# A change to a kernel

A Trainium2 kernel in raw Bass. Each change is traced through the code before it is run; then its result is given, and at the end why.

## The inputs

From the reference program:

~~~python
D_MODEL = 1024
BATCH = 1
SEQ = 256
DEPTH = 2
CONV_CH = D_MODEL // 2
CONV_WIDTH = 31
DIFF_QK_DIM = 64
DIFF_V_DIM = 2 * DIFF_QK_DIM
DIFF_HEADS = D_MODEL // 256
MOBA_HEAD_DIM = 64
MOBA_HEADS = D_MODEL // 128
MOBA_BLOCK = 256
MOBA_TOPK = 3
MOBA_Q_CHUNK = 32
ATTN_Q_BLOCK = 128
D_FF = 4 * D_MODEL
ROPE_THETA = 10000.0
N_BRANCHES = 3
LN_EPS = 1e-5
NEG = -1e30
DEEPNORM_ALPHA = (2.0 * DEPTH) ** 0.25
DEEPNORM_BETA = (8.0 * DEPTH) ** -0.25
COLS_CONV = 2 * CONV_CH
COLS_DIFF_QK = 2 * DIFF_HEADS * DIFF_QK_DIM
COLS_DIFF_V = DIFF_HEADS * DIFF_V_DIM
COLS_MOBA = MOBA_HEADS * MOBA_HEAD_DIM
COLS_GATE = N_BRANCHES * D_MODEL
IN_COLS = COLS_CONV + 2 * COLS_DIFF_QK + COLS_DIFF_V + 3 * COLS_MOBA + COLS_GATE
DEPTH_2 = 1
N_HEADS = 8
HEAD_DIM = 64
ATTN_WIDTH = N_HEADS * HEAD_DIM
KV_RANK = 128
IDX_HEADS = 8
IDX_DIM = 64
TOPK_MAX = 256
Q_BLOCK = 128
CHUNK = 128
GMLP_GROUPS = 4
GMLP_GROUP_DIM = 128
GMLP_WIDTH = GMLP_GROUPS * GMLP_GROUP_DIM
NUM_BUCKETS = 32
def setup_inputs(seed=0):
    out = dict(first_inputs(seed))
    for name, value in second_inputs(seed + 1).items():
        if name != "x":
            out[name + "_2"] = value
    return out
def setup_inputs(seed=0):
    import zlib
    import numpy as np
    out = dict(_drawn_inputs(seed))
    spreads = {}
    factors = {'b_gate': 5.037,
     'conv_b': 4.14,
     'conv_ln_g': 10.295,
     'conv_ln_b': 4.185,
     'lam_q1': 5.681,
     'lam_k1': 2.8,
     'lam_q2': 3.899,
     'lam_k2': 5.542,
     'diff_subln_g': 4.717,
     'b_ff1': 3.237,
     'kv_norm_g_2': 64.0,
     'ln_v_g_2': 162.52,
     'ln_v_b_2': 63.808,
     'b_spatial_2': 143.972,
     'norm1_g_2': 3.248,
     'norm2_g_2': 16.386,
     'router_group_b_2': 20.917,
     'router_expert_b_2': 50.815,
     'final_norm_g_2': 200.0,
     'rel_bias_2': 5.256}
    for name, (base, spread) in spreads.items():
        noise = np.random.default_rng([zlib.crc32(name.encode()), seed]).standard_normal(out[name].shape)
        drawn = base * np.exp(spread * noise) if base else spread * noise
        out[name] = __import__('jax').numpy.asarray(drawn.astype(out[name].dtype))
    for name, factor in factors.items():
        out[name] = (out[name] * factor).astype(out[name].dtype)
    return out
~~~

## The kernel

This version passes the check below. Parts that the changes do not touch are left out, as marked.

~~~python
import math
from contextlib import ExitStack
import numpy as np
import concourse.bass as bass
from concourse import mybir
F32, F32R, I32 = mybir.dt.float32, mybir.dt.float32r, mybir.dt.int32
ALU, ACT, AX = mybir.AluOpType, mybir.ActivationFunctionType, mybir.AxisListType
P = 128
T = 256
TT = T // P
D = 1024
KC = D // P
BANK = 512
NEG = -1e30
LAYERS = 2
CONV_CH, CONV_W = 512, 31
CC = CONV_CH // P
PAD = CONV_W - 1
# ... lines 19 to 33 left out
RAW, SPLIT = 4, 2
RAW_CREDIT, SPLIT_CREDIT = RAW, SPLIT
X_CREDIT = 3
UCOLS = 2048
# ... lines 38 to 40 left out
def unit_cols(u):
    return 12 * P if U_BR <= u < U_WO else UCOLS
N_HEADS, KV_RANK, TOPK, EPS = 8, 128, 64, 1e-6
N_EXPERTS = 32
# ... lines 45 to 48 left out
W_QI, W_K, W_Q, W_V, W_U, W_GA, W_GB, W_PB, W_PA, W_OUT, W_R = 0, 2, 3, 5, 7, 9, 13, 17, 19, 21, 25
K_COLS = KV_RANK + 64 + 8
LOADS = {W_K: 2, W_R: 2}
# ... lines 52 to 59 stand in the diff
    return 48 if U_BR <= u % UNITS < U_WO else 16
def raw_count(u):
    return sum(raw_inc(v) for v in range(u % RAW, u + 1, RAW))
RAW_INCS = [raw_count(UNITS - RAW + s) for s in range(RAW)]
PARAMS, CONSTS, BCASTS = 6 * 16, 4 * 16, 6 * 16
def bc(ap, axis, n):
    a = ap.unsqueeze(axis)
    shape = list(a.shape)
    shape[axis] = n
    return a.broadcast_to(shape)
def build(nc, t, out):
    ctx = ExitStack()
    with ctx:
        def sb(name, shape, dt=F32):
            return ctx.enter_context(nc.sbuf_tensor(name, shape, dt))
        def sem(name):
            return ctx.enter_context(nc.semaphore(name))
        raw = sb("raw", [P, RAW, UCOLS])
        with ExitStack() as dense:
            w_hi = dense.enter_context(nc.sbuf_tensor("w_hi", [P, SPLIT, UCOLS], F32R))
            w_lo = dense.enter_context(nc.sbuf_tensor("w_lo", [P, SPLIT, UCOLS], F32R))
        w_exp = sb("w_exp", [P, 2 * SPLIT, UCOLS])
        xT_hi = sb("xT_hi", [P, KC, T], F32R)
        xT_lo = sb("xT_lo", [P, KC, T], F32R)
        br_hi = sb("br_hi", [P, 3, CC, T], F32R)
        br_lo = sb("br_lo", [P, 3, CC, T], F32R)
        h_hi = br_hi[:, 0].rearrange("p (s c) t -> p s c t", s=2)
        h_lo = br_lo[:, 0].rearrange("p (s c) t -> p s c t", s=2)
# ... lines 88 to 104 stand in the diff
        rot = sb("rot", [P, 4, TT, HD])
        prm_all = sb("prm_all", [P, LAYERS, C_ALL])
        prm = sb("prm", [P, C_ALL])
# ... lines 108 to 112 left out
        row_cw = E[0:CONV_W * CC].rearrange("p s i t -> p (s i t)")[:, 0:LAYERS * P].rearrange("p (l c) -> p l c", l=LAYERS)
# ... lines 114 to 125 left out
        ps = ctx.enter_context(nc.psum_tensor("ps", [P, 8, BANK], F32))
        ACC, PT_B, O_B, TB, UB = 0, 2, 3, 4, 5
        ln_y = gT[:, 0:8, :].rearrange("p (a c) t -> p a (c t)", a=TT)
        ln_junk = gT[:, 8:16, :].rearrange("p (a c) t -> p a (c t)", a=TT)
        hn = gT[:, 16:24, :].rearrange("p (a c) t -> p a (c t)", a=TT)
        gel_s = gT[:, 16:18, :].rearrange("p c t -> p (c t)")
        gel_x = gT[:, 18:20, :].rearrange("p c t -> p (c t)")
        w_uk = gT[:, 20:22, :].rearrange("p c t -> p (c t)")
        w_uv = gT[:, 22:24, :].rearrange("p c t -> p (c t)")
        w_ukT = lnb[:, 0, 0:512].rearrange("p (c r) -> p c r", c=4)
        q2T, qiT = qkT[:, 0], qkT[:, 1]
# ... lines 137 to 143 stand in the diff
        ki2 = pT[:, 256:512].rearrange("p (a i d) -> p a i d", a=TT, i=2)
        o_lat = hflat[:, 768:1024].rearrange("p (i q) -> p i q", i=2)
# ... lines 146 to 166 stand in the diff
        slot_ids, slot_id, w_slot, most = rot_f[:, 0:CAP], rot_f[:, CAP:CAP + 1], rot_f[:, CAP + 2:CAP + 4], rot_f[:, CAP + 4:CAP + 5]
# ... lines 168 to 174 stand in the diff
        wi = sb("wi", [P, TT, 8])
        bsT = sb("bsT", [P, 4])
        rb = sb("rb", [P, 36])
        wdesc = sb("wdesc", [P, 8])
        rtT = lnb[0:36, 1, 0:T]
# ... lines 180 to 182 left out
        member, pos = rt[:, 5], rt[:, 4]
        rowsT = lamv[0:32].rearrange("p a d -> p (a d)").rearrange("p (k t) -> p k t", k=2)
        z_row = nc.dram_tensor("z_row", (N_HEADS, 512), F32, kind="Internal").ap()
        z_dram = nc.dram_tensor("z_dram", (N_HEADS, P, 512), F32, kind="Internal")
        rows_dram = nc.dram_tensor("rows_dram", (N_EXPERTS, 2, T), F32, kind="Internal").ap()
# ... lines 188 to 199 left out
        rt_copied, rt_mm, rt_log, rt_in, rt_exp, comb_ready, rowsT_c, rows_stored = [sem(x) for x in (
            "rt_copied", "rt_mm", "rt_log", "rt_in", "rt_exp", "comb_ready", "rowsT_c", "rows_stored")]
        RT_BACK, RT_POS, RT_ROWS = 1, 2, 3
        bias_in = [sem(f"bias_in{q}") for q in range(2)]
        rows_in = [sem(f"rows_in{q}") for q in range(2)]
        slots_in, pos_ready, more_ready, h2_hid, h2_lod = [sem(x) for x in (
            "slots_in", "pos_ready", "more_ready", "h2_hid", "h2_lod")]
        duo_in = [sem(f"duo_in{s}") for s in range(RING)]
        duo_used, picked, gathered, gath_c, put_ready = [sem(x) for x in (
            "duo_used", "picked", "gathered", "gath_c", "put_ready")]
        th_done, g_out, he_ready, heT_done, heT_c, y_done = [sem(x) for x in (
            "th_done", "g_out", "he_ready", "heT_done", "heT_c", "y_done")]
        y_hid, y_lod, scattered = [[sem(f"{x}{h}") for h in range(2)] for x in ("y_hid", "y_lod", "scattered")]
        summed, shifted = sem("summed"), sem("shifted")
# ... lines 214 to 249 left out
        score = ps[:, 0:2, 0:T]
        value = ps[:, O_B, 0:P]
        moba_o = rope[:, 0:2, T:T + P]
# ... lines 253 to 272 stand in the diff
            return [(kind, s) for kind, s in order if 0 <= s < 8]
        def latent_task(w, half):
            slot = 2 * (w - X_S) + half
            return slot if 0 <= slot < 8 else None
        def latent_pe(pe, kind, s):
            a, p = s // 4, s % 4
            if kind == "transpose":
# ... lines 280 to 322 left out
        def latent_dve(dve, kind, s):
            a, p = s // 4, s % 4
            if kind == "output":
                dve.wait_ge(a2_hi, s + 1)
                nc.vector.tensor_tensor(br_lo[:, 0, p, a * P:(a + 1) * P], ps[:, TB, 0:P], br_hi[:, 0, p, a * P:(a + 1) * P].bitcast(F32), ALU.subtract).then_inc(a2_lo, 1)
        @block.sync
        def _(sp):
# ... lines 330 to 334 left out
            for l in range(LAYERS):
                base = l * UNITS
                for u in range(U_BR):
                    if (l, u) == (0, RAW):
                        for dst, src in ((row_cw, t["conv_w"].rearrange("l k o (c p) -> (k o c) l p", p=P)),
# ... lines 340 to 344 left out
                            sp.dma_start(dst, src).then_inc(prm_in, 16)
                        for dst, src in ((rot[:], t["c_rot"].rearrange("k (a p) d -> p k a d", p=P)), (mask[:], t["c_mask"]), (t5, t["c_t5"]), (relb, t["rel_bias_2"])):
                            sp.dma_start(dst, src).then_inc(const_in, 16)
                    load(base, u, unit3(raw, u % RAW, KC, 256), w_in[:, bass.ds(l * KC, KC), COLS_OF[u] * 256:(COLS_OF[u] + 1) * 256])
                    if u == 12:
                        sp.wait_ge(x_out, l * 8 + X_CREDIT)
                        sp.wait_ge(z_row_in, 16)
                        for i, name in enumerate(("ln1_g", "ln1_b", "b_ff2")):
                            sp.dma_start(lnb[:, i, :], t[name][bass.ds(l, 1), :].rearrange("o d -> (o d)").partition_broadcast(P)).then_inc(lnb1_in, 16)
                for c in range(KC):
                    u = U_BR + c
                    sp.wait_ge(split_done, base + u + 1)
                    for b in range(3):
                        sp.dma_start(unit3(raw, u % RAW, 12, P)[:, b * CC:(b + 1) * CC, :],
                                     w_br[b][:, bass.ds(l * CC, CC), c * P:(c + 1) * P]).then_inc(raw_in[u % RAW], 16)
# ... lines 360 to 368 left out
                sp.wait_ge(x_out, l * 8 + 4 + X_CREDIT)
                for i, name in enumerate(("ln2_g", "ln2_b")):
                    sp.dma_start(lnb[:, i, :], t[name][bass.ds(l, 1), :].rearrange("o d -> (o d)").partition_broadcast(P)).then_inc(lnb2_in, 16)
                with sp.Fori(0, FFJ // 2 - 1) as i:
                    for q in range(2):
                        u = U_FF + 3 + 2 * q
                        j = i * 2 + (2 + q)
                        sp.wait_ge(split_done, base + i * 4 + (u + 1))
                        sp.dma_start(unit3(raw, u % RAW, KC, 256), w_f1[:, bass.ds(l * KC, KC), bass.ds(j * 256, 256)]).then_inc(raw_in[u % RAW], 16)
                        sp.wait_ge(split_done, base + i * 4 + (u + 2))
                        sp.dma_start(unit3(raw, (u + 1) % RAW, 2, D), w_f2[:, bass.ds(l * (D_FF // P) + i * 4 + 2 * (1 + q), 2), :]).then_inc(raw_in[(u + 1) % RAW], 16)
                ff2(UNITS - 1, FFJ - 1)
            w2 = t["w_in_2"].rearrange("o (k p) n -> p (o k) n", p=P)
            def load2(w, src, k, n, at=0, m=None):
                m = n if m is None else m
                if at == 0:
                    sp.wait_ge(split_done, G2 + w + 1)
                u = G2 + w
                sp.dma_start(unit3(raw, u % RAW, k, n)[:, :, at:at + m], src).then_inc(raw_in[u % RAW], 16)
# ... lines 388 to 392 left out
                for j in range(n):
                    load2(w0 + j, w2[:, :, o + 256 * j:o + 256 * (j + 1)], KC, 256)
            for w0, name in ((W_PB, "w_proj_b_2"), (W_PA, "w_proj_a_2")):
# ... lines 396 to 436 stand in the diff
                with sp.Fori(0, ROUNDS - 1) as r:
                    moe_loads(r)
            for a in range(TT):
                sp.wait_ge(normed, 2 * TT + a + 1)
                sp.dma_start(out.rearrange("o (a p) d -> p (o a) d", p=P)[:, a, :], x_nat[:, a, :]).then_inc(stored, 16)
            sp.wait_ge(stored, 16 * TT)
        @block.gpsimd
        def _(pool):
            nc.gpsimd.memset(hpad[:, :, 0:PAD], 0.0).then_inc(setup_p, 1)
# ... lines 446 to 454 left out
            pool.dma_start(z_dram.ap(), bc(z_row, 1, P)).then_inc(z_stored, 16)
            pool.wait_ge(x_out, LAYERS * 8 + X_CREDIT)
            pool.dma_start(lnb[:, 0, :], t["norm1_g_2"].rearrange("o d -> (o d)").partition_broadcast(P)).then_inc(late_in, 16)
# ... lines 458 to 470 left out
            def bias_load(s):
# ... lines 472 to 474 left out
                src = bass.AP(z_dram, 2 * p * P * 512 + 255 - a * P, [[511, P], [P * 512, 2], [1, P * (a + 1)]])
                pool.dma_start(bias_t[:, s % 2, :, 0:P * (a + 1)], src).then_inc(bias_in[s % 2], 16)
            bias_load(0)
            for s in range(8):
# ... lines 479 to 484 left out
                nc.gpsimd.tensor_tensor(b, b, bc(selm[:, s // 4, 0:nk], 1, 2), ALU.add).then_inc(bm_ready, 1)
            pool.wait_ge(ql_done, 4)
            pool.dma_start(lnb[:, 0, :], t["final_norm_g_2"].partition_broadcast(P)).then_inc(late_in, 16)
            pool.wait_ge(sp_out, TT)
            pool.dma_start(slot_ids, t["c_slots"].partition_broadcast(P)).then_inc(slots_in, 16)
            for i in range(2):
                pool.dma_start(slot_id[i * CAP:(i + 1) * CAP], t["c_slots"].rearrange("(s o) -> s o", o=1)).then_inc(slots_in, 16)
        @block.scalar
        def _(act):
# ... lines 494 to 505 left out
            for l in range(LAYERS):
# ... lines 507 to 528 left out
                for u in range(U_BR):
                    split_hi(u + 2)
                    bank = ps[:, UB + u % 3, :]
# ... lines 532 to 700 left out
            for w in range(W_PB):
# ... lines 702 to 706 left out
                bank = ps[:, UB + w % 3, :]
# ... lines 708 to 721 left out
                elif w < W_GA:
# ... lines 723 to 726 left out
                    nc.scalar.activation(gel_x, bank, ACT.Copy, scale=0.5).then_inc(ev2, 1)
                    act.wait_ge(gel_poly, n + 1)
                    nc.scalar.activation(gel_s, gel_s, ACT.Tanh, scale=2.0 * GELU_C).then_inc(gel_th, 1)
                else:
                    g = 2 * (w - W_GA)
                    nc.scalar.activation(gT[:, g:g + 2, :], two, ACT.Tanh, scale=0.5).then_inc(ev2, 1)
# ... lines 733 to 750 left out
            for w in range(W_PB, W_OUT):
                hi2(G2 + w + 2, W_COLS.get(w + 2, UCOLS))
                if w >= W_PA:
                    j = w - W_PA
                    act.wait_ge(proj_a, j + 1)
                    nc.scalar.activation(xT_hi[:, 4 * j:4 * j + 4, :], gT[:, 4 * j:4 * j + 4, :], ACT.Copy, scale=0.5).then_inc(pm_hi, 1)
# ... lines 757 to 770 left out
            act.wait_ge(rt_mm, RT_ROWS)
            nc.scalar.activation(rowsT[:, 0], ps[0:32, 6, 0:T], ACT.Copy)
            nc.scalar.activation(rowsT[:, 1], ps[0:32, 6, T:2 * T], ACT.Copy, scale=0.5).then_inc(rowsT_c, 1)
# ... lines 774 to 803 stand in the diff
                with act.Fori(0, ROUNDS - 1) as r:
                    moe_round(r)
            square_sums(x_nat, 2, (3, 3))
        @block.vector
        def _(dve):
# ... lines 809 to 823 left out
            def split(base, u, n=UCOLS, i=None):
                turn = (base + u) if i is None else (base + i + u)
                dve.wait_ge(hi_done, turn + 1)
                nc.vector.tensor_tensor(w_lo[:, u % SPLIT, 0:n], raw[:, u % RAW, 0:n], w_hi[:, u % SPLIT, 0:n].bitcast(F32), ALU.subtract).then_inc(split_done, 1)
            dve.sem_inc(split_done, RAW_CREDIT)
            split(0, 0)
            for l in range(LAYERS):
# ... lines 831 to 835 left out
                def make_xT(k):
                    for b in range(4):
                        dve.wait_ge(xT_hid, l * 8 + k * 4 + b + 1)
                        nc.vector.tensor_tensor(xT_lo[:, 2 * b:2 * b + 2, :], ps[:, ACC + b, :].rearrange("p (c t) -> p c t", c=2),
                                                xT_hi[:, 2 * b:2 * b + 2, :].bitcast(F32), ALU.subtract).then_inc(xT_lod, 1)
                def layer_norm(k, u):
# ... lines 842 to 848 left out
                    for a in range(TT):
# ... lines 850 to 856 left out
                        nc.vector.tensor_scalar(mv[:, a, 0:1], ln_sum[:, a, 0:1], ln_sum[:, a, 1:2], -1.0 / D, ALU.add, ALU.mult).then_inc(ln_mean, 1)
# ... lines 858 to 869 left out
                for u in range(U_BR):
# ... lines 871 to 910 left out
                    if u in U_QK:
# ... lines 912 to 924 left out
                        nc.vector.tensor_tensor(r2[:, :, :, half:HD], x[:, :, :, 0:half], bc(rot[:, q + 1, :, half:HD], 2, 4), ALU.mult).then_inc(rotated, 1)
                        dve.wait_ge(rotated, l * 8 + n + 1)
                        nc.vector.tensor_tensor(rope[:, n % 2, :], rope[:, n % 2, :], rope[:, 2, :], ALU.add).then_inc(roped, 1)
                    for n in range(conv_taps(u), conv_taps(u + 1)):
                        k, c = conv[n]
                        w = prm[:, C_CW + k * CC + c:C_CW + k * CC + c + 1]
                        if k == 0:
                            nc.vector.tensor_scalar(cv[:, c, :], hpad[:, c, 0:T], w, prm[:, C_CB + c:C_CB + c + 1], ALU.mult, ALU.add).then_inc(conv_link, 1)
                        else:
                            dve.wait_ge(conv_link, l * len(conv) + n - 1)
                            nc.vector.scalar_tensor_tensor(out=cv[:, c, :], in0=hpad[:, c, k:k + T], scalar=w, in1=cv[:, c, :], op0=ALU.mult, op1=ALU.add).then_inc(conv_link, 1)
                    if u == 21:
                        dve.wait_ge(csum_done, l * 2 + 1)
                        nc.vector.scalar_tensor_tensor(out=cv[:], in0=bc(ps[:, TB, T:2 * T], 1, CC), scalar=-1.0 / CONV_CH, in1=cv[:], op0=ALU.mult, op1=ALU.add).then_inc(c_dev, 1)
                    if u == 22:
# ... lines 940 to 946 stand in the diff
                        v, y, z = (rope[:, 0, 0:T], rope[:, 1, 0:T], rope[:, 2, 0:T])
                        link(nc.vector.tensor_scalar(v, ps[:, TB, T:2 * T], 1.0 / CONV_CH, LN_EPS, ALU.mult, ALU.add))
                        nc.vector.tensor_tensor(heads, heads, bc(gsub[:, l, :], 1, 8), ALU.mult).then_inc(o_normed, 1)
                        rsqrt_seed(v, y)
                        rsqrt_step(v, y, z)
                    if u == 24:
                        rsqrt_step(v, y, z)
                        rsqrt_step(v, y, z)
                        nc.vector.tensor_tensor(cv[:], cv[:], bc(y, 1, CC), ALU.mult).then_inc(c_norm, 1)
                    if u == 26:
                        dve.wait_ge(c_tanh, l + 1)
                        nc.vector.scalar_tensor_tensor(out=cv[:], in0=hpad[:, :, PAD:], scalar=1.0, in1=cv[:], op0=ALU.add, op1=ALU.mult).then_inc(c_silu, 1)
                    for s in (u - 14,) + ((TASKS - 2, TASKS - 1) if u == U_BR - 1 else ()):
                        if 8 <= s < TASKS:
                            a, h = s % 2, (s % 8) // 2
                            dve.wait_ge(pv_copied, l * TASKS + s + 1)
                            nc.vector.tensor_tensor(br_lo[:, 2, h, a * P:(a + 1) * P], moba_o[:, s % 2, :],
                                                    br_hi[:, 2, h, a * P:(a + 1) * P].bitcast(F32), ALU.subtract).then_inc(moba_lo, 1)
                    if 24 <= u < 28:
                        h = u - 24
                        dve.wait_ge(oT_hid, l * 4 + h + 1)
                        nc.vector.tensor_tensor(br_lo[:, 1, h, :], ps[:, TB, 0:T], br_hi[:, 1, h, :].bitcast(F32), ALU.subtract).then_inc(oT_lod, 1)
                    if u == 27:
                        dve.wait_ge(c_hi, l + 1)
                        nc.vector.tensor_tensor(br_lo[:, 0], cv[:], br_hi[:, 0].bitcast(F32), ALU.subtract).then_inc(c_lo, 1)
                def mixed_lo(c):
                    dve.wait_ge(m_hi, l * KC + c + 1)
                    nc.vector.scalar_tensor_tensor(out=xT_lo[:, c, :], in0=mix[:, c % 2, 0, :], scalar=0.5, in1=xT_hi[:, c, :].bitcast(F32), op0=ALU.mult, op1=ALU.subtract).then_inc(m_lo, 1)
# ... lines 975 to 998 left out
                def square(j, j0):
# ... lines 1000 to 1002 left out
                    nc.vector.tensor_tensor(ff_s[:, j0, :], ff_r[:, j0, :], ff_r[:, j0, :], ALU.mult).then_inc(ff_sq, 1)
# ... lines 1004 to 1218 left out
            nc.vector.tensor_tensor(ge, gl, over(col[0], 4), ALU.subtract).then_inc(rt_in, 1)
# ... lines 1220 to 1234 left out
            nc.vector.tensor_tensor(es, es, over(col[0], 8), ALU.subtract).then_inc(rt_in, 1)
# ... lines 1236 to 1259 left out
            for a in range(TT):
                last = nc.vector.tensor_tensor(comb[:, a].rearrange("p (g e) -> p g e", g=4), bc(oh[:, a], 2, 8), bc(o1[:, a], 1, 4), ALU.mult)
            last.then_inc(comb_ready, 1)
            dve.wait_ge(rt_mm, RT_POS)
            then(nc.vector.scalar_tensor_tensor(out=pos, in0=ps[:, 7, 0:64].rearrange("p (a e) -> p a e", a=TT), scalar=1e4, in1=member, op0=ALU.add, op1=ALU.mult))
            then(nc.vector.tensor_reduce(most, ps[:, 7, 64:96], AX.X, ALU.max))
            nc.vector.tensor_scalar(pos, pos, -1e4, None, ALU.add).then_inc(pos_ready, 1)
            nc.vector.tensor_scalar(more[:], most[0:1], float(CAP), None, ALU.is_gt).then_inc(more_ready, 1)
# ... lines 1268 to 1316 stand in the diff
                    moe_round(r)
            nc.vector.memset(nw[:, 2, 7:8], 0.0).then_inc(x_out, 1)
            rms_rows(2, x_nat, lnb[:, 0, :])
        @block.tensor
        def _(pe):
# ... lines 1322 to 1360 left out
            for l in range(LAYERS):
# ... lines 1362 to 1372 left out
                def scores(s):
# ... lines 1374 to 1376 left out
                    kind, c, a = 2 * (s // 8), (s % 8) // 2, s % 2
# ... lines 1378 to 1649 left out
            for k, x in enumerate((pos, comb)):
                for a in range(TT):
                    last = nc.tensor.transpose(ps[0:32, 6, k * T + a * P:k * T + (a + 1) * P], x[:, a, :], ident[:])
# ... lines 1653 to 1722 stand in the diff
            with pe.If(pe.value_load(more[0:1, 0:1]) > 0):
                with pe.Fori(0, ROUNDS - 1) as r:
                    moe_round(r)
_OUT = ((1, T, D), "float32")
def constants():
# ... lines 1728 to 1738 left out
    t5 = (np.arange(32)[:, None] == bucket[None, :]) & (n >= 0)[None, :]
# ... lines 1740 to 1757 left out
~~~

## The check

Each version is built for the chip and then run in the instruction-level simulator with its race detector on. The run must end, and the outputs must be finite and agree with the reference within bounds. A version can fail by a data race, a semaphore race, a deadlock, NaN or inf, wrong values, a read of memory that it has not written, or a refusal by the build. The simulator fills memory that was never written with NaN and refuses most reads of bytes that still belong to an earlier tile. The race detector takes semaphore waits and drains, with what follows from them, as order. Queue order serves between TensorE's matmuls and transposes, except in the row-tile case below; on another engine it does not order a compute instruction's write after an earlier compute instruction's read, whatever the distance. It also counts as data races, when nothing orders them, two engines on one PSUM bank and 32-partition quadrant, reads included; two matmuls from different row tiles of one tiling mode into one bank and quadrant; and two Pool instructions in which different Q7 cores both read or both write the same 16 partitions, the cores being counted from each operand's start partition. A wait on an engine's compute instruction covers its earlier compute instructions. Most reads of SBUF or PSUM bytes last written under another tensor's name are refused, padding included.

## Change 1, to the kernel above

~~~diff
--- before.py
+++ after.py
@@ -52,8 +52,10 @@
 W_COLS = {W_K: KC * K_COLS, W_R: KC * 36}
 CAP = 64
 PAIRS, ROUNDS = N_EXPERTS // 2, T // CAP
-DUOS, RING = 3 * PAIRS, 6
+QUADS = PAIRS // 2
+DUOS, RING, RING_R = 3 * PAIRS, 7, 6
 XG_B, GU_B, Y_BANKS = 4, 5, (6, 7)
+GATHER_BANKS = (4, 7, 4, 7)
 PROJ_BANKS = ((5, 6), (7, 4))
 X_IX, X_TOP, X_QL, X_LNV, X_SP, X_YB, X_S = 4, 6, 8, 8, 10, 11, 11
 def raw_inc(u):
@@ -88,17 +90,19 @@
         x_nat = sb("x_nat", [P, TT, D])
         lnb = sb("lnb", [P, 3, D])
         gT = sb("gT", [P, 24, T])
-        cv = sb("cv", [P, CC, T])
-        hpad = sb("hpad", [P, CC, PAD + T])
-        rope = sb("rope", [P, 3, 512])
+        cvh = sb("cvh", [P, CC * (PAD + 2 * T)])
+        cv = cvh[:, 0:CC * T].rearrange("p (c t) -> p c t", c=CC)
+        hpad = cvh[:, CC * T:].rearrange("p (c t) -> p c t", c=CC)
+        ro = sb("ro", [P, 5 * 512])
+        rope = ro[:, 0:3 * 512].rearrange("p (a b) -> p a b", a=3)
+        o_nat = ro[:, 3 * 512:].rearrange("p (s h d) -> p s h d", s=TT, h=4)
         E = sb("E", [P, 2, 2, T])
         pT = sb("pT", [P, 512])
-        o_nat = sb("o_nat", [P, TT, 4, P])
         qkT = sb("qkT", [P, 4, 4, T])
         vv = sb("vv", [P, 2, TT, 512])
-        mix = rope[:].rearrange("p a b -> p (a b)").rearrange("p (s b t) -> p s b t", s=2, b=3)
+        mix = ro[:, 0:3 * 512].rearrange("p (s b t) -> p s b t", s=2, b=3)
         ff_r = E[:].rearrange("p s i t -> p s (i t)")
-        ff_s = o_nat[:].rearrange("p s h d -> p s (h d)")
+        ff_s = ro[:, 3 * 512:].rearrange("p (s c) -> p s c", s=2)
         ident = sb("ident", [P, P])
         ones = sb("ones", [P, P])
         mask = sb("mask", [P, P])
@@ -137,7 +141,7 @@
         q_latT = qkT[:, 2:4].rearrange("p a c t -> p (a c) t")
         E2 = qkT[:, 0:2].rearrange("p a (b i) t -> p (a b) i t", i=2)
         ug, vg = vv[:, 0], vv[:, 1]
-        hflat = hpad[:].rearrange("p c t -> p (c t)")
+        hflat = cvh[:, CC * T:]
         ckv = hflat[:, 0:256].rearrange("p (a r) -> p a r", a=TT)
         ckvT = hflat[:, 256:512]
         kiT = hflat[:, 512:768]
@@ -146,21 +150,25 @@
         idx = rope[:, 0, :].rearrange("p (a k) -> p a k", a=TT)
         rel = rope[:, 1:3, :].rearrange("p s (i k) -> p s i k", i=2)
         selm = cv[:, 0:2, :]
-        bias_t = o_nat[:].rearrange("p s h d -> p s (h d)").rearrange("p s (i k) -> p s i k", i=2)
+        bias_t = ro[:, 3 * 512:].rearrange("p (s i k) -> p s i k", s=2, i=2)
         ws_nat = lamv[:].rearrange("p a d -> p (a d)").rearrange("p (g j) -> p g j", g=4)
         wsT = rot[:].rearrange("p k a d -> p (k a d)").rearrange("p (g i) -> p g i", g=4)
         kvg = gsub[:, 0, :]
         lnv_g, lnv_b = lnb[:, 2, 0:512], lnb[:, 2, 512:1024]
         h2_hi, h2_lo = [x[:, 0:2].rearrange("p a c t -> p a (c t)") for x in (br_hi, br_lo)]
-        xg = gT[:, 16:24, :].rearrange("p c t -> p (c t)").rearrange("p (q c s) -> p q c s", q=2, c=KC)
-        picks = xT_hi[:, 0:TT, :].rearrange("p a (q e s) -> p a q e s", q=2, e=2)
+        def xg_chunk(quad, k):
+            if quad % 2 == 0:
+                return gT[:, 16 + k, :]
+            return lnb[:, 1 + k // 4, (k % 4) * T:(k % 4 + 1) * T]
+        picks = xT_hi[:, 0:4, :].rearrange("p (a q) (e s) -> p a q e s", a=TT, e=4)
         place = [xT_lo[:, q, :].rearrange("p (a t) -> p a t", a=TT) for q in range(2)]
-        y_hi, y_lo = [[x[:, 2 + 2 * h:4 + 2 * h, :].rearrange("p c t -> p (c t)") for h in range(2)] for x in (xT_hi, xT_lo)]
+        y_hi, y_lo = [[x[:, 4 + 2 * h:6 + 2 * h, :].rearrange("p c t -> p (c t)") for h in range(2)] for x in (xT_hi, xT_lo)]
         heT = gT[:, 4, :].rearrange("p (c s) -> p c s", c=2)
         duos = [[qkT[:, 0:2].rearrange("p a c t -> p (a c t)"), qkT[:, 2:4].rearrange("p a c t -> p (a c t)")],
                 [vv[:].rearrange("p i a c -> p (i a c)"), gT[:, 8:16, :].rearrange("p c t -> p (c t)")],
                 [raw[:, 2, :], raw[:, 3, :]], [raw[:, 0, :], raw[:, 1, :]],
-                [w_exp[:, 0, :], w_exp[:, 1, :]], [w_exp[:, 2, :], w_exp[:, 3, :]]]
+                [w_exp[:, 0, :], w_exp[:, 1, :]], [w_exp[:, 2, :], w_exp[:, 3, :]],
+                [cvh[:, 0:UCOLS], ro[:, 0:UCOLS]]]
         slot_rows = E[:]
         eg, he = gT[:, 0:2, :], gT[:, 2:4, :]
         rot_f = rot[:].rearrange("p k a d -> p (k a d)")
@@ -168,7 +176,7 @@
         later = pT[:, 0:P]
         placed = pT[:].rearrange("p (q t) -> p q t", q=2)
         more = sb("more", [1, 1], I32)
-        t5 = o_nat[0:32].rearrange("p s h d -> p (s h d)")[:, 0:512]
+        t5 = ro[0:32, 3 * 512:4 * 512]
         relb = lnb[0:32, 2, 512:512 + N_HEADS]
         t5_row = lnb[0:N_HEADS, 2, 0:512]
         nm2, rs2 = sb("nm2", [P, 4, 2]), sb("rs2", [P, 4, 2])
@@ -253,20 +261,18 @@
         EV_A = U_BR - len(U_QK) + FFJ
         EV_D = len(U_QK) + KC
         EV_A_IN = U_BR - len(U_QK)
-        def moe_counts(r, i):
-            def plus(count, per_round, per_turn):
-                v = count if r is None else r * per_round + (count + per_round)
-                return v if i is None else i * per_turn + v
+        def moe_counts(r):
+            def plus(count, per_round):
+                return count if r is None else r * per_round + (count + per_round)
             return plus
-        def moe_steps(eng, step):
-            for p in range(3):
-                step(p)
-            with eng.Fori(0, (PAIRS - 4) // 2) as i:
-                for p in (3, 4):
-                    step(p, i)
-            step(PAIRS - 1)
-        def duo_arrived(eng, d, r, i):
-            eng.wait_ge(duo_in[d % RING], moe_counts(r, i)(32 * (d // RING + 1), 32 * DUOS // RING, 32))
+        def duo_slot(r, d):
+            return d % RING if r is None else d % RING_R
+        def duo_arrived(eng, r, d):
+            if r is None:
+                eng.wait_ge(duo_in[d % RING], 32 * (d // RING + 1))
+            else:
+                of_first = len([v for v in range(DUOS) if v % RING == d % RING_R])
+                eng.wait_ge(duo_in[d % RING_R], r * (32 * DUOS // RING_R) + 32 * (of_first + d // RING_R + 1))
         def latent_steps(w, half):
             slot = 2 * (w - X_S) + half
             order = [("transpose", slot - 2), ("values", slot - 3), ("output", slot - 4)]
@@ -396,41 +402,45 @@
                 for j in range(2):
                     load2(w0 + j, t[name].rearrange("o (k p) n -> p (o k) n", p=P)[:, :, 512 * j:512 * (j + 1)], CC, 512)
             e_in = [t[n].rearrange("o e (p k) n -> p (o e) (k n)", p=P) for n in ("w_gate_2", "w_up_2", "w_down_2")]
-            def load_duo(p, kind, i=None):
-                d = 3 * p + kind
+            def load_duo(d, r=None):
+                s = duo_slot(r, d)
                 for e in range(2):
-                    n = slice(2 * p + e, 2 * p + e + 1) if i is None else bass.ds(i * 4 + (2 * p + e), 1)
-                    sp.dma_start(duos[d % RING][e], e_in[kind][:, n, :].rearrange("p o n -> p (o n)")).then_inc(duo_in[d % RING], 16)
+                    n = 2 * (d // 3) + e
+                    sp.dma_start(duos[s][e], e_in[d % 3][:, n:n + 1, :].rearrange("p o n -> p (o n)")).then_inc(duo_in[s], 16)
             sp.wait_ge(t2_done, 8)
-            load_duo(0, 0)
+            load_duo(0)
             for k in range(4):
                 load2(W_OUT + k, t["w_out_2"].rearrange("o (k p) n -> p (o k) n", p=P)[:, 2 * k:2 * k + 2, :], 2, D)
             sp.wait_ge(ybT_done, 2)
             sp.wait_ge(proj_a, 2)
-            load_duo(0, 1)
+            load_duo(1)
             load2(W_R, t["router_group_w_2"].rearrange("o (k p) n -> p (o k) n", p=P), KC, 36, 0, 4)
             load2(W_R, t["router_expert_w_2"].rearrange("o (k p) n -> p (o k) n", p=P), KC, 36, 4, 32)
             sp.wait_ge(split_done, G2 + W_R - 2 + 1 + RAW_CREDIT)
-            load_duo(0, 2)
+            load_duo(2)
             sp.wait_ge(split_done, G2 + W_R + 1 + RAW_CREDIT)
-            load_duo(1, 0)
+            load_duo(3)
             sp.wait_ge(unit_done, G2 + W_R + 1 + SPLIT_CREDIT)
-            load_duo(1, 1)
-            load_duo(1, 2)
+            load_duo(4)
+            load_duo(5)
+            load_duo(6)
             sp.wait_ge(rows_stored, 16)
             def moe_loads(r):
-                def step(p, i=None):
+                plus = moe_counts(r)
+                for p in range(PAIRS):
                     if p >= 2 or r is not None:
-                        sp.wait_ge(put_ready, moe_counts(r, i)(p - 1, PAIRS, 2))
+                        sp.wait_ge(put_ready, plus(p - 1, PAIRS))
                     for e in range(2):
-                        src = rows_dram[2 * p + e:2 * p + e + 1] if i is None else rows_dram[bass.ds(i * 4 + (2 * p + e), 1)]
+                        src = rows_dram[2 * p + e:2 * p + e + 1]
                         sp.dma_start(slot_rows[e * CAP:(e + 1) * CAP, p % 2], src.rearrange("o k t -> (o k t)").partition_broadcast(CAP).rearrange("s (k t) -> s k t", k=2)).then_inc(rows_in[p % 2], 16)
-                    for kind in range(3):
-                        if r is None and p < 2:
-                            continue
-                        sp.wait_ge(duo_used, moe_counts(r, i)(3 * p + kind + 1 - RING, DUOS, RING))
-                        load_duo(p, kind, i)
-                moe_steps(sp, step)
+                    for d in range(3 * p, 3 * p + 3):
+                        if r is None:
+                            if d >= RING:
+                                sp.wait_ge(duo_used, d + 1 - RING)
+                                load_duo(d)
+                        else:
+                            sp.wait_ge(duo_used, plus(d + 1 - RING_R if d >= RING_R else 0, DUOS))
+                            load_duo(d, r)
             moe_loads(None)
             sp.wait_ge(more_ready, 1)
             with sp.If(sp.value_load(more[0:1, 0:1]) > 0):
@@ -774,30 +784,34 @@
             act.wait_ge(rowsT_c, 1)
             act.dma_start(rows_dram, rowsT).then_inc(rows_stored, 16)
             def moe_round(r):
-                def gather_copy(p, g, i=None):
-                    act.wait_ge(gathered, moe_counts(r, i)(2 * p + g + 1, 2 * PAIRS, 4))
-                    nc.scalar.activation(xg[:, p % 2, 4 * g:4 * g + 4], ps[:, XG_B, :].rearrange("p (c s) -> p c s", c=4), ACT.Copy).then_inc(gath_c, 1)
-                def step(p, i=None):
-                    plus, q = moe_counts(r, i), p % 2
-                    act.wait_ge(duo_used, plus(3 * p + 2, DUOS, RING))
+                plus = moe_counts(r)
+                def gather_copy(n):
+                    quad, j = n // 4, n % 4
+                    act.wait_ge(gathered, plus(n + 1, 4 * QUADS))
+                    bank = ps[:, GATHER_BANKS[j] if quad == 0 else XG_B, :].rearrange("p (c s) -> p c s", c=2)
+                    for c in range(2):
+                        last = nc.scalar.activation(xg_chunk(quad, 2 * j + c), bank[:, c, :], ACT.Copy)
+                    last.then_inc(gath_c, 1)
+                for n in range(4):
+                    gather_copy(n)
+                for p in range(PAIRS):
+                    q = p % 2
+                    act.wait_ge(duo_used, plus(3 * p + 2, DUOS))
                     nc.scalar.activation(eg[:, q, :], ps[:, GU_B, 0:T], ACT.Tanh, scale=0.5).then_inc(th_done, 1)
-                    if p < PAIRS - 1:
-                        gather_copy(p + 1, 0, i)
-                    act.wait_ge(heT_done, plus(p + 1, PAIRS, 2))
+                    if p // 2 < QUADS - 1:
+                        gather_copy(4 + 2 * p)
+                    act.wait_ge(heT_done, plus(p + 1, PAIRS))
                     nc.scalar.activation(heT, ps[:, GU_B, 0:2 * P].rearrange("p (c s) -> p c s", c=2), ACT.Copy).then_inc(heT_c, 1)
-                    if p < PAIRS - 1:
-                        gather_copy(p + 1, 1, i)
+                    if p // 2 < QUADS - 1:
+                        gather_copy(5 + 2 * p)
                     for h in range(2):
                         if h == 0:
-                            act.wait_ge(y_done, plus(p + 1, PAIRS, 2))
+                            act.wait_ge(y_done, plus(p + 1, PAIRS))
                         else:
-                            act.wait_ge(duo_used, plus(3 * p + 3, DUOS, RING))
+                            act.wait_ge(duo_used, plus(3 * p + 3, DUOS))
                         if p >= 1 or r is not None:
-                            act.wait_ge(scattered[h], plus(p, PAIRS, 2))
+                            act.wait_ge(scattered[h], plus(p, PAIRS))
                         nc.scalar.activation(y_hi[h], ps[:, Y_BANKS[h], :], ACT.Copy).then_inc(y_hid[h], 1)
-                for g in range(2):
-                    gather_copy(0, g)
-                moe_steps(act, step)
             moe_round(None)
             act.wait_ge(more_ready, 1)
             with act.If(act.value_load(more[0:1, 0:1]) > 0):
@@ -940,7 +954,7 @@
                         dve.wait_ge(pv_copied, l * TASKS + 8)
                         link(nc.vector.tensor_scalar(nw[:, 0, :], ss[:], 1.0 / P, LN_EPS, ALU.mult, ALU.add))
                         rsqrt(nw[:, 0, :], nw[:, 1, :], nw[:, 2, :])
-                        heads = o_nat[:].rearrange("p a h d -> p (a h) d")
+                        heads = ro[:, 3 * 512:].rearrange("p (h d) -> p h d", d=P)
                         link(nc.vector.tensor_tensor(heads, heads, bc(nw[:, 1, :], 2, P), ALU.mult))
                     if u == 23:
                         dve.wait_ge(csum_done, l * 2 + 2)
@@ -1268,49 +1282,46 @@
             dve.wait_ge(slots_in, 48)
             dve.wait_ge(pos_ready, 1)
             def moe_round(r):
-                def pick_tokens(p, i=None):
-                    plus = moe_counts(r, i)
+                plus = moe_counts(r)
+                def pick_tokens(quad):
+                    if quad >= 2:
+                        dve.wait_ge(gathered, plus(4 * quad - 4, 4 * QUADS))
+                    ids = slot_ids.unsqueeze(1).unsqueeze(1).broadcast_to([P, TT, 4, CAP])
+                    nc.vector.tensor_tensor(picks[:, :, quad % 2], ids, bc(pos[:, :, 4 * quad:4 * quad + 4], 3, CAP), ALU.is_equal).then_inc(picked, 1)
+                def place_slots(p):
+                    q = p % 2
+                    dve.wait_ge(rows_in[q], plus(32 * (p // 2 + 1), 16 * PAIRS))
                     if p >= 2:
-                        dve.wait_ge(gathered, plus(2 * p - 2, 2 * PAIRS, 4))
-                    at = pos[:, :, 2 * p:2 * p + 2] if i is None else pos[:, :, bass.ds(i * 4 + 2 * p, 2)]
-                    ids = slot_ids.unsqueeze(1).unsqueeze(1).broadcast_to([P, TT, 2, CAP])
-                    nc.vector.tensor_tensor(picks[:, :, p % 2], ids, bc(at, 3, CAP), ALU.is_equal).then_inc(picked, 1)
-                def place_slots(p, i=None):
-                    plus, q = moe_counts(r, i), p % 2
-                    dve.wait_ge(rows_in[q], plus(32 * (p // 2 + 1), 16 * PAIRS, 32))
-                    if p >= 2:
-                        dve.wait_ge(scattered[1], plus(p - 1, PAIRS, 2))
+                        dve.wait_ge(scattered[1], plus(p - 1, PAIRS))
                     nc.vector.tensor_scalar(place[q], slot_rows[:, q, 0, :].rearrange("p (a t) -> p a t", a=TT), slot_id, None, ALU.is_equal)
                     nc.vector.scalar_tensor_tensor(out=placed[:, q, :], in0=slot_rows[:, q, 0, :], scalar=slot_id, in1=slot_rows[:, q, 1, :], op0=ALU.is_equal, op1=ALU.mult, accum_out=w_slot[:, q:q + 1]).then_inc(put_ready, 1)
-                def step(p, i=None):
-                    plus, q = moe_counts(r, i), p % 2
-                    if 1 <= p < PAIRS - 1:
-                        pick_tokens(p + 1, i)
-                    place_slots(p, i)
-                    dve.wait_ge(th_done, plus(p + 1, PAIRS, 2))
-                    nc.vector.scalar_tensor_tensor(out=eg[:, q, :], in0=eg[:, q, :], scalar=1.0, in1=ps[:, GU_B, 0:T], op0=ALU.add, op1=ALU.mult).then_inc(g_out, 1)
-                    dve.wait_ge(put_ready, plus(p + 1, PAIRS, 2))
-                    dve.wait_ge(g_out, plus(p + 1, PAIRS, 2))
-                    nc.vector.scalar_tensor_tensor(out=he[:, q, :].rearrange("p (c n) -> p n c", c=2), in0=eg[:, q, :].rearrange("p (n c) -> p n c", c=2), scalar=w_slot[:, q:q + 1],
-                                                   in1=ps[:, GU_B, T:2 * T].rearrange("p (n c) -> p n c", c=2), op0=ALU.mult, op1=ALU.mult).then_inc(he_ready, 1)
-                    for h in range(2):
-                        dve.wait_ge(y_hid[h], plus(p + 1, PAIRS, 2))
-                        nc.vector.tensor_tensor(y_lo[h], ps[:, Y_BANKS[h], :], y_hi[h].bitcast(F32), ALU.subtract).then_inc(y_lod[h], 1)
                 if r is not None:
                     nc.vector.tensor_scalar(slot_ids, slot_ids, float(CAP), None, ALU.add).then_inc(shifted, 1)
                     nc.vector.tensor_scalar(slot_id, slot_id, float(CAP), None, ALU.add).then_inc(shifted, 1)
                     dve.wait_ge(shifted, r * 2 + 2)
                 pick_tokens(0)
                 pick_tokens(1)
-                moe_steps(dve, step)
-                plus = moe_counts(r, None)
+                for p in range(PAIRS):
+                    q = p % 2
+                    if q == 0 and 1 <= p // 2 < QUADS - 1:
+                        pick_tokens(p // 2 + 1)
+                    place_slots(p)
+                    dve.wait_ge(th_done, plus(p + 1, PAIRS))
+                    nc.vector.scalar_tensor_tensor(out=eg[:, q, :], in0=eg[:, q, :], scalar=1.0, in1=ps[:, GU_B, 0:T], op0=ALU.add, op1=ALU.mult).then_inc(g_out, 1)
+                    dve.wait_ge(put_ready, plus(p + 1, PAIRS))
+                    dve.wait_ge(g_out, plus(p + 1, PAIRS))
+                    nc.vector.scalar_tensor_tensor(out=he[:, q, :].rearrange("p (c n) -> p n c", c=2), in0=eg[:, q, :].rearrange("p (n c) -> p n c", c=2), scalar=w_slot[:, q:q + 1],
+                                                   in1=ps[:, GU_B, T:2 * T].rearrange("p (n c) -> p n c", c=2), op0=ALU.mult, op1=ALU.mult).then_inc(he_ready, 1)
+                    for h in range(2):
+                        dve.wait_ge(y_hid[h], plus(p + 1, PAIRS))
+                        nc.vector.tensor_tensor(y_lo[h], ps[:, Y_BANKS[h], :], y_hi[h].bitcast(F32), ALU.subtract).then_inc(y_lod[h], 1)
                 for h in range(2):
-                    dve.wait_ge(scattered[h], plus(PAIRS, PAIRS, 2))
+                    dve.wait_ge(scattered[h], plus(PAIRS, PAIRS))
                     for a in range(TT):
                         cols = slice(h * BANK, (h + 1) * BANK)
                         last = nc.vector.tensor_tensor(x_nat[:, a, cols], x_nat[:, a, cols], ps[:, ACC + 2 * a + h, :], ALU.add)
                 last.then_inc(summed, 1)
-                dve.wait_ge(summed, plus(1, 1, 0))
+                dve.wait_ge(summed, plus(1, 1))
             moe_round(None)
             with dve.If(dve.value_load(more[0:1, 0:1]) > 0):
                 with dve.Fori(0, ROUNDS - 1) as r:
@@ -1653,70 +1664,71 @@
             last.then_inc(rt_mm, 1)
             pe.wait_ge(h2_lod, 1)
             def moe_round(r):
-                def gather(p, g, i=None):
-                    plus, q = moe_counts(r, i), p % 2
-                    if g == 0:
-                        pe.wait_ge(picked, plus(p + 1, PAIRS, 2))
-                    if p or g:
-                        pe.wait_ge(gath_c, plus(2 * p + g, 2 * PAIRS, 4))
-                    for m in range(4):
-                        k = 4 * g + m
-                        for n, x in enumerate((h2_hi, h2_lo)):
+                plus = moe_counts(r)
+                def gather(n):
+                    quad, j = n // 4, n % 4
+                    if j == 0:
+                        pe.wait_ge(picked, plus(quad + 1, QUADS))
+                    if n >= 2:
+                        pe.wait_ge(gath_c, plus(n if n >= 4 else n - 1, 4 * QUADS))
+                    for c in range(2):
+                        k = 2 * j + c
+                        for i, x in enumerate((h2_hi, h2_lo)):
                             for a in range(TT):
-                                last = nc.tensor.matmul(ps[:, XG_B, m * P:(m + 1) * P], x[:, a, k * P:(k + 1) * P], picks[:, a, q], start=n == 0 and a == 0, stop=n == 1 and a == TT - 1)
+                                last = nc.tensor.matmul(ps[:, GATHER_BANKS[j] if quad == 0 else XG_B, c * T:(c + 1) * T], x[:, a, k * P:(k + 1) * P], picks[:, a, quad % 2],
+                                                        start=i == 0 and a == 0, stop=i == 1 and a == TT - 1)
                     last.then_inc(gathered, 1)
-                def inner(p, kind, i=None):
-                    plus, d = moe_counts(r, i), 3 * p + kind
-                    duo_arrived(pe, d, r, i)
+                def inner(p, kind):
+                    d = 3 * p + kind
+                    duo_arrived(pe, r, d)
                     if kind == 0 and (p or r is not None):
-                        pe.wait_ge(heT_c, plus(p, PAIRS, 2))
+                        pe.wait_ge(heT_c, plus(p, PAIRS))
                     for k in range(KC):
-                        if kind == 0 and k % 4 == 0:
-                            pe.wait_ge(gath_c, plus(2 * p + k // 4 + 1, 2 * PAIRS, 4))
+                        if kind == 0 and p % 2 == 0 and k % 2 == 0:
+                            pe.wait_ge(gath_c, plus(2 * p + k // 2 + 1, 4 * QUADS))
                         for e in range(2):
                             s = slice(e * CAP, (e + 1) * CAP)
-                            last = nc.tensor.matmul(ps[s, GU_B, kind * T:(kind + 1) * T], xg[:, p % 2, k, s], duos[d % RING][e][:, k * T:(k + 1) * T], start=k == 0, stop=k == KC - 1)
+                            x = xg_chunk(p // 2, k)[:, (2 * (p % 2) + e) * CAP:(2 * (p % 2) + e + 1) * CAP]
+                            last = nc.tensor.matmul(ps[s, GU_B, kind * T:(kind + 1) * T], x, duos[duo_slot(r, d)][e][:, k * T:(k + 1) * T], start=k == 0, stop=k == KC - 1)
                     last.then_inc(duo_used, 1)
-                def outer(p, i=None):
-                    plus, d = moe_counts(r, i), 3 * p + 2
-                    duo_arrived(pe, d, r, i)
-                    pe.wait_ge(heT_c, plus(p + 1, PAIRS, 2))
+                def outer(p):
+                    d = 3 * p + 2
+                    duo_arrived(pe, r, d)
+                    pe.wait_ge(heT_c, plus(p + 1, PAIRS))
                     for h in range(2):
                         if p or r is not None:
-                            pe.wait_ge(y_lod[h], plus(p, PAIRS, 2))
+                            pe.wait_ge(y_lod[h], plus(p, PAIRS))
                         for c in range(2):
                             for e in range(2):
                                 s = slice(e * CAP, (e + 1) * CAP)
-                                last = nc.tensor.matmul(ps[s, Y_BANKS[h], :], heT[:, c, s], duos[d % RING][e][:, c * D + h * BANK:c * D + (h + 1) * BANK], start=c == 0, stop=c == 1)
+                                last = nc.tensor.matmul(ps[s, Y_BANKS[h], :], heT[:, c, s], duos[duo_slot(r, d)][e][:, c * D + h * BANK:c * D + (h + 1) * BANK], start=c == 0, stop=c == 1)
                         last.then_inc(y_done if h == 0 else duo_used, 1)
-                def scatter(d, i=None):
+                def scatter(p):
                     for h in range(2):
-                        pe.wait_ge(y_lod[h], moe_counts(r, i)(d + 1, PAIRS, 2))
+                        pe.wait_ge(y_lod[h], plus(p + 1, PAIRS))
                         for a in range(TT):
                             for k, y in enumerate((y_lo[h], y_hi[h])):
-                                last = nc.tensor.matmul(ps[:, ACC + 2 * a + h, :], place[d % 2][:, a, :], y, start=d == 0 and k == 0, stop=d == PAIRS - 1 and k == 1)
+                                last = nc.tensor.matmul(ps[:, ACC + 2 * a + h, :], place[p % 2][:, a, :], y, start=p == 0 and k == 0, stop=p == PAIRS - 1 and k == 1)
                         last.then_inc(scattered[h], 1)
-                def step(p, i=None):
-                    plus, q = moe_counts(r, i), p % 2
-                    inner(p, 0, i)
-                    inner(p, 1, i)
-                    if p < PAIRS - 1:
-                        gather(p + 1, 0, i)
-                    if p >= 1:
-                        scatter(p - 1, i)
-                    pe.wait_ge(he_ready, plus(p + 1, PAIRS, 2))
-                    for c in range(2):
-                        last = nc.tensor.transpose(ps[:, GU_B, c * P:(c + 1) * P], he[:, q, c * P:(c + 1) * P], ident[:])
-                    last.then_inc(heT_done, 1)
-                    if p < PAIRS - 1:
-                        gather(p + 1, 1, i)
-                    outer(p, i)
                 if r is not None:
                     pe.wait_ge(summed, r + 1)
-                for g in range(2):
-                    gather(0, g)
+                for n in range(4):
+                    gather(n)
                 pe.wait_ge(rowsT_c, 1)
-                moe_steps(pe, step)
+                for p in range(PAIRS):
+                    inner(p, 0)
+                    inner(p, 1)
+                    if p // 2 < QUADS - 1:
+                        gather(4 + 2 * p)
+                    if p >= 1:
+                        scatter(p - 1)
+                    pe.wait_ge(he_ready, plus(p + 1, PAIRS))
+                    for c in range(2):
+                        last = nc.tensor.transpose(ps[:, GU_B, c * P:(c + 1) * P], he[:, p % 2, c * P:(c + 1) * P], ident[:])
+                    last.then_inc(heT_done, 1)
+                    if p // 2 < QUADS - 1:
+                        gather(5 + 2 * p)
+                    outer(p)
                 scatter(PAIRS - 1)
             moe_round(None)
             pe.wait_ge(more_ready, 1)
~~~

### Trace

1. Hunks in order.
   - Constants: `QUADS = 8`, `RING` 6→7, `RING_R = 6`, `GATHER_BANKS = (4, 7, 4, 7)`.
   - Buffers: `cv` and `hpad` become views of `cvh`; `rope` and `o_nat` become views of `ro`. `mix`, `ff_s`, `hflat`, `bias_t`, `t5` and `heads` are re-expressed.
   - MoE views: `xg` becomes `xg_chunk` (gT chunks 16..23, or lnb rows 1 and 2). `picks` takes xT_hi chunks 0..3; `y_hi`/`y_lo` take chunks 4..7. A seventh duo sits on `cvh`/`ro`.
   - Counting: `moe_counts` loses the turn argument, `moe_steps` goes, `duo_slot` is new and `duo_arrived` is rewritten.
   - SP: seven duos preloaded, loads unrolled, ring of six in later rounds.
   - ACT: gather copies of two chunks, numbered n = 0..31.
   - DVE: picks per quad, loops unrolled.
   - PE: gathers per quad with 256 columns, waits renumbered.

2. Views. `cvh` has 4·(30+512) = 2168 columns. `cv` is 0:1024; `hpad` is 1024:2168, which is 1144 = 4·286, so `c=CC` gives PAD+T = 286. `ro` has 2560: `rope` 0:1536, `o_nat` 1536:2560 = 2·4·128. `bias_t` is 2·2·256 = 1024. `t5` is `ro[0:32, 1536:2048]`, the former first 512 columns of `o_nat`. Total bytes are those of the old four tensors, so space does not grow. Every old view of these bytes now has one tensor name, so no refusal under another name arises from the merge.

3. Duo 6 is `cvh[:, 0:UCOLS], ro[:, 0:UCOLS]`; 2048 fits 2168 and 2560. Is anything still using those bytes when it is loaded? They hold `selm`, `ckv`, `ckvT`, `kiT`, `o_lat`, `idx`, `rel` and half of `bias_t`, all attention data of the last block. The load follows `sp.wait_ge(unit_done, G2 + W_R + 1 + SPLIT_CREDIT)`, so the router matmuls are complete. Those depend on the normalised residual, hence on the output projection, hence on the attention outputs, whose producers consumed those views. Pool's bias add comes before `bm_ready`, which the attention path needs. The router's own scratch is `rt`, whose definition is left out; the printed views that name the changed buffers show none of it there. Nothing printed touches `cvh` or `ro` after the load except PE's duo reads and SP's later first-round loads into slot 6.

4. Ring, first round. Loads 0..6 fill slots 0..6. In `moe_loads(None)` d=7 waits `duo_used` ≥ 1, meaning duo 0 is consumed, and reuses slot 0. d=24 waits ≥ 18, covering d=17 of the same slot 3. d=47 waits ≥ 41, covering d=40 of slot 5. `duo_used` rises in d order: inner, inner, then outer at h=1. PE waits `32 * (d // RING + 1)`: d=7 needs 64, d=47 needs 32·7 = 224. Each slot has one duo in flight, so full counts are exact.

5. Ring, later rounds. Slots 0..5 each saw seven first-round duos (0, 7, ..., 42 for slot 0; 5, ..., 47 for slot 5), so `of_first` = 7. r=0, d=0 needs 32·8 = 256; d=47 needs 32·(7+7+1) = 480; r=1, d=0 needs 256+256 = 512, the next one. Loads d<6 wait `plus(0, DUOS)` = 48, the whole previous round consumed; d=6 waits 48+1. Slot 6 stays idle. The counts close.

6. Rows. SP for pair p waits `put_ready` ≥ p−1, which covers place p−2 of the same `slot_rows` half. In a later round p=0 gives 15, covering place 14. Could SP stall rows behind duos? Reaching rows p needs the wait for d=3p−1, `duo_used` ≥ 3p−7, whose last duo is 3p−8 in pair p−3. No cycle.

7. `picks`: `(a q) (e s)` over chunks 0..3 gives [128, 2, 2, 4, 64]; `picks[:, a, q]` is 256 contiguous columns. `ids` is [128, 2, 4, 64] and `pos[:, :, 4q:4q+4]` broadcast matches. Reuse: quad 2 waits `gathered` ≥ 4, quad 7 waits ≥ 24, each covering the quad two before. Picks are issued at p=2 (quad 2) through p=12 (quad 7). PE gathers quad 2 at p=2 with `picked` ≥ 3; DVE reaches that pick after pair 1's `y_lo`, which PE has already fed. No deadlock. Chunks 2, 3 and 4..7 of xT were router operands; DVE had waited for `rt_mm` before picking, and ACT's `y_hi` comes much later through PE.

8. Gather banks. n=0 writes bank 4, n=1 bank 7, n=2 bank 4 after `gath_c` ≥ 1, n=3 bank 7 after ≥ 2. n=4 goes to bank 4 after ≥ 4; n=5 after ≥ 5; n=31 after ≥ 31. Is bank 7 free at n=1? DVE read `ps[:, 7, 0:64]` and `ps[:, 7, 64:96]` for `pos` and `most`; gather 0 waits `picked` ≥ 1, a later DVE instruction, so those reads are covered. Outer(0) writes bank 7 after inner(0) waited `gath_c` ≥ 4, so copy 3 is done. In a later round n=1 follows `pe.wait_ge(summed, r + 1)`, past the last `y_hi`/`y_lo` reads. n=0 into bank 4 is safe because inner(14) waited `gath_c` for 2·14+3+1 = 32.

9. Accumulation flags. Each c opens with start and finishes four matmuls before c=1 starts. The start of c=1 clears bits over the bank, not data, as the Trainium skill's PSUM page says, and c=0 has no further addition. 512 fp32 columns fit the bank.

10. `xg_chunk` contents. Copy n writes chunks 2j and 2j+1 of quad n//4. Inner(p) takes columns (2(p%2)+e)·64, expert 4·(p//2)+2(p%2)+e = 2p+e, which matches the weights. p=0 waits 1..4, p=2 waits 5..8, p=14 waits 29..32; odd p reuses them. Buffer reuse: copy 8 (quad 2) follows `duo_used` ≥ 8, so inner reads of pairs 0 and 1 are finished. The copy's increment sits on the second ACT instruction and covers the first.

11. Does lnb hold live data? Row 0 is the final gain, untouched. Row 1 had `rtT`, read by PE before `rt_mm`; row 2 had `lnv_*`, `relb` and `t5_row`, all long consumed. ACT's first write there is copy 4, after `gathered` ≥ 5, so behind those PE reads. The gT 20..23 halves were `hn` and `w_uv`; PE waits `h2_lod` before gathering, which orders them too.

12. ACT and PE orders at p: tanh after inner 1, gather 4+2p, transposes, heT copy, gather 5+2p, outer. Both sides issue them in the same order, and gathers stop at p=13 with n=31 on both. Gate, up and down use `d % 3` and n = 2(d//3)+e, as before.

13. Weighing. No printed line yields a race, a stuck count or a wrong operand. The riskiest access is the DMA of duo 6 over `cvh` and `ro`, closed by `sp.wait_ge(unit_done, G2 + W_R + 1 + SPLIT_CREDIT)`; next is bank 7 for gathers, closed by the `picked` wait. The residue is left-out code that might use lnb rows 1, 2 or the merged scratch late. The forecast is a pass.

Verdict before the run: it passes the check (chance of passing: 82 in 100).

### Result

The version passed the check.

## Why change 1 passed

A near version failed with a data race:

~~~text
PsumBankConflict: PSUM bank conflict (core 0): Activation READ(ps) and the earlier PE WRITE(ps) both use PSUM bank 6, partitions 0-31, and nothing orders them: the earlier instruction is PE instruction #7452 and engine Activation is only synchronized with PE instructions through #7436.
Prior Instruction I-12491 :  PE Matmult out=[dt.float32@ps_set+3328:[[4096, 128], [1, 256]]] in=[dt.float32r@xT_hi_set+512:[[2048, 128], [1, 256]], dt.float32r@br_lo_set+1408:[[3072, 128], [1, 128]]] start_tensor_calc=False stop_tensor_calc=True tile_size=(128, 128) tile_position=(0, 0)  update:S[gathered]++1
[cut]
~~~

From that version to this one:

~~~diff
--- before.py
+++ after.py
@@ -56,5 +56,5 @@
 DUOS, RING, RING_R = 3 * PAIRS, 7, 6
 XG_B, GU_B, Y_BANKS = 4, 5, (6, 7)
-GATHER_BANKS = (4, 6, 7, 4)
+GATHER_BANKS = (4, 7, 4, 7)
 PROJ_BANKS = ((5, 6), (7, 4))
 X_IX, X_TOP, X_QL, X_LNV, X_SP, X_YB, X_S = 4, 6, 8, 8, 10, 11, 11
@@ -1670,6 +1670,6 @@
                     if j == 0:
                         pe.wait_ge(picked, plus(quad + 1, QUADS))
-                    if n == 3 or n >= 4:
-                        pe.wait_ge(gath_c, plus(n if n >= 4 else 1, 4 * QUADS))
+                    if n >= 2:
+                        pe.wait_ge(gath_c, plus(n if n >= 4 else n - 1, 4 * QUADS))
                     for c in range(2):
                         k = 2 * j + c
~~~

The easiest place to break is the first four gathers, which PE issues before `pe.wait_ge(rowsT_c, 1)`. Bank 6 may still be in use then: ACT copies `ps[0:32, 6, 0:T]` and `ps[0:32, 6, T:2 * T]` into `rowsT`.

The near version had `GATHER_BANKS = (4, 6, 7, 4)`. The message's matmul writes at ps+3328 = 6·512 + 256, from br_lo+1408 (a = 1, k = 3), and increments `gathered`. That is the last matmul of gather n=1. ACT is synchronized with PE only through #7436, so #7452 is unordered with its read of bank 6, partitions 0-31. The read is likely one of the two `rowsT` copies.

Here `GATHER_BANKS = (4, 7, 4, 7)` keeps the first gathers off bank 6. Within `moe_round`, PE first writes bank 6 in `outer(0)`, behind the `rowsT_c` wait. Bank 7's last printed readers before the first gathers are DVE's `pos` and `most` instructions. `pe.wait_ge(picked, ...)` waits on a later DVE instruction, and the stated check says a wait covers the engine's earlier ones.

Reusing banks 4 and 7 within the four needs `if n >= 2:`, which waits for copy 0 at n=2 and copy 1 at n=3.

The deciding rule, two engines on one bank and quadrant, comes from the message and the check. The Trainium skill's PSUM page also calls such an overlap a hardware error on trn2.

The trace in hindsight. The forecast was right. Step 8 decided it: it closed bank 7 with the `picked` wait and the reuse of banks 4 and 7 with the `gath_c` waits.

Step 11's "gT 20..23 halves were `hn` and `w_uv`" is incomplete: 20..21 also held `w_uk`.

The trace never named the `rowsT` readers of bank 6 or the `rowsT_c` wait, the hazard the near version met. Step 13 ranked duo 6 above the banks.

Steps 3, 7 and 11 rest partly on left-out router and attention code. The pass settles their doubts for the simulator, on the paths its inputs take; whether the later rounds of step 5 ran is not printed.

To carry over. When work issued ahead of a wait is given more PSUM banks, list each bank's last reader or writer on other engines and check that a wait before the first new write covers it, not one placed after.
